# A change to a kernel

A Trainium2 kernel in Tile. Each change is traced through the code before it is run; then its result is given, and at the end why.

## The inputs

From the reference program:

~~~python
D_MODEL = 2048
BATCH = 1
SEQ = 512
DEPTH = 1
CHUNK = 64
PLE_DIM = 256
EPS = 1e-6
A_HEADS = 8
A_HEAD_DIM = 128
A_WIDTH = A_HEADS * A_HEAD_DIM
IDX_HEADS = 16
IDX_DIM = 64
TOPK_MAX = 256
R_HEADS = 8
R_KEY_DIM = 128
R_VAL_DIM = 128
R_WIDTH = R_HEADS * R_VAL_DIM
ROPE_BASE = 10000.0
N_BUCKETS = 32
MAX_DISTANCE = 128
SPLITS = (A_WIDTH, A_WIDTH, A_WIDTH, A_WIDTH,
          IDX_HEADS * IDX_DIM, IDX_DIM, IDX_HEADS,
          R_HEADS * R_KEY_DIM, R_HEADS * R_KEY_DIM,
          R_WIDTH, R_WIDTH,
          D_MODEL, D_MODEL)
IN_WIDTH = int(sum(SPLITS))
SPLIT_POINTS = tuple(int(s) for s in np.cumsum(SPLITS)[:-1])
kernel_name = 'hybrid_dsa_retention_gated_block'
_drawn_inputs = setup_inputs
def setup_inputs(seed: int = 0) -> dict:
    key = jax.random.key(seed)
    ks = jax.random.split(key, 14)
    f32 = jnp.float32
    x = jax.random.normal(ks[0], (BATCH, SEQ, D_MODEL), f32)
    p = jax.random.normal(ks[1], (DEPTH, BATCH, SEQ, PLE_DIM), f32)
    offsets = jax.random.randint(ks[2], (BATCH, 1), 0, 64) * CHUNK
    positions = (offsets + jnp.arange(SEQ)[None, :]).astype(jnp.int32)
    w_in = jax.random.normal(ks[3], (DEPTH, D_MODEL, IN_WIDTH), f32) * D_MODEL ** -0.5
    norm_gain = 1.0 + 0.02 * jax.random.normal(ks[4], (DEPTH, D_MODEL), f32)
    w_a_out = jax.random.normal(ks[5], (DEPTH, A_WIDTH, D_MODEL), f32) * A_WIDTH ** -0.5
    w_b_out = jax.random.normal(ks[6], (DEPTH, R_WIDTH, D_MODEL), f32) * R_WIDTH ** -0.5
    w_o = jax.random.normal(ks[7], (DEPTH, D_MODEL, D_MODEL), f32) * D_MODEL ** -0.5
    ret_gn_gain = 1.0 + 0.02 * jax.random.normal(ks[8], (DEPTH, R_WIDTH), f32)
    w_ple = jax.random.normal(ks[9], (DEPTH, PLE_DIM, D_MODEL), f32) * PLE_DIM ** -0.5
    w_ple_gate = jax.random.normal(ks[10], (DEPTH, D_MODEL, D_MODEL), f32) * D_MODEL ** -0.5
    rel_bias = 0.5 * jax.random.normal(ks[11], (N_BUCKETS, A_HEADS), f32)
    final_gain = 1.0 + 0.02 * jax.random.normal(ks[12], (D_MODEL,), f32)
    return {'x': x, 'p': p, 'positions': positions, 'w_in': w_in, 'norm_gain': norm_gain,
            'w_a_out': w_a_out, 'w_b_out': w_b_out, 'w_o': w_o, 'ret_gn_gain': ret_gn_gain,
            'w_ple': w_ple, 'w_ple_gate': w_ple_gate, 'rel_bias': rel_bias,
            'final_gain': final_gain}
def setup_inputs(seed=0):
    import zlib
    import numpy as np
    out = dict(_drawn_inputs(seed))
    spreads = {}
    factors = {'norm_gain': 4.383, 'ret_gn_gain': 8.0, 'rel_bias': 3.247, 'final_gain': 2.908}
    for name, (base, spread) in spreads.items():
        noise = np.random.default_rng([zlib.crc32(name.encode()), seed]).standard_normal(out[name].shape)
        drawn = base * np.exp(spread * noise) if base else spread * noise
        out[name] = __import__('jax').numpy.asarray(drawn.astype(out[name].dtype))
    for name, factor in factors.items():
        out[name] = (out[name] * factor).astype(out[name].dtype)
    return out
~~~

## The kernel

This version passes the check below. Parts that the changes do not touch are left out, as marked.

~~~python
import collections
import contextlib
import heapq
import math
import concourse.bass as bass
import concourse.tile as tile
from concourse import mybir
F32 = mybir.dt.float32
F32R = mybir.dt.float32r
BF = mybir.dt.bfloat16
HF = mybir.dt.float16
I32 = mybir.dt.int32
AF = mybir.ActivationFunctionType
OP = mybir.AluOpType
L = 512
D = 2048
KT = D // 128
NH = 8
# ... lines 19 to 29 left out
def block_kernel(tc, xT, pT, posb, posq, w_in, w_v, w_k, w_a, w_b, w_o, w_ple, w_gate,
                 w_gt, w_pt, fgb, tab, xg, cst, dec, out, out_a, out_b):
    nc = tc.nc
    pe, dve, act, pool, sp = nc.tensor, nc.vector, nc.scalar, nc.gpsimd, nc.sync
    with contextlib.ExitStack() as ctx:
        cp = ctx.enter_context(tc.tile_pool(name="consts", bufs=1))
        up = ctx.enter_context(tc.tile_pool(name="slots", bufs=U_BUFS))
        bp = ctx.enter_context(tc.tile_pool(name="big", bufs=BIG_BUFS))
        wp = ctx.enter_context(tc.tile_pool(name="weights", bufs=W_BUFS))
        sm = ctx.enter_context(tc.tile_pool(name="small", bufs=8))
        pp = ctx.enter_context(tc.tile_pool(name="psum", bufs=8, space=bass.MemoryType.PSUM))
        dp = ctx.enter_context(tc.tile_pool(name="dram", bufs=1, space=bass.MemoryType.DRAM))
        if MANUAL:
            ctx.enter_context(tc.manual_schedule())
        def U(name, dt=F32):
            return up.tile([128, L], dt, name=name, tag="u")
        def B(name, dt=F32):
            return bp.tile([128, 1280], dt, name=name, tag="b")
        def P(name):
            return pp.tile([128, L], F32, name=name, tag="p")
        def S(name, n):
            return sm.tile([128, n], F32, name=name, tag=f"s{n}")
        def tok(t):
            return slice(128 * t, 128 * t + 128)
        raws = []
        units = []
        loaded = {}
        raw_tiles = {}
        unfinished = {}
        state = {"raw": 0, "split": 0, "rate": BG_RATE}
        in_raws = set()
        def raw(src, k0, nk, cols, plus=None):
            raws.append((src, k0, nk, cols, plus))
            return len(raws) - 1
        def block(src, chunks, cols=128):
            ids, k0 = [], 0
            for nk in chunks:
                ids.append(len(units))
# ... lines 68 to 86 stand in the diff
                i = state["raw"]
# ... lines 88 to 93 stand in the diff
                raw_tiles[i] = t
                if plus is not None:
                    add_block(i, plus)
                state["raw"] += 1
        def split_to(n):
            while state["split"] < min(n, len(units)):
                i = state["split"]
                load_to(i + 1)
                r, plus, nk, cols = units[i]
# ... lines 103 to 109 stand in the diff
                    h, l = (U(n, F32R).rearrange("p (a c) -> p a c", c=cols) for n in ("wh4", "wl4"))
                else:
                    h, l = (view(wp.tile([128, 8, 128], F32R, name=n, tag=n), nk, cols) for n in ("wh", "wl"))
                if i == 0:
                    dve.tensor_copy(h, raw)
                else:
                    act.activation(h, raw, AF.Copy)
                def rest(r=r, plus=plus, l=l, raw=raw, h=h):
                    if unfinished.pop(r, None) is None:
                        return
                    dve.tensor_sub(l, raw, h.bitcast(F32))
                    if isinstance(plus, int):
                        dve.tensor_add(raw, raw, view(raw_tiles[plus], nk, cols))
                    elif plus is not None:
                        add_block(r, plus)
                unfinished[r] = rest
                later(1 if i else 0, rest)
                loaded[i] = (h, l)
                state["split"] += 1
        todo = collections.deque()
        bg = collections.deque()
        soon = []
        tick = [0, 0]
        def later(n, f):
            if n <= 0:
                return f()
            tick[1] += 1
            heapq.heappush(soon, (tick[0] + n, tick[1], f))
        def step():
# ... lines 139 to 141 left out
            f = todo.popleft() if todo else None
            if f is not None:
                f()
            elif bg and tick[0] % state["rate"] == 0:
                bg.popleft()()
        def drain():
            while todo or soon:
                step()
        def ksteps(ids):
            return [(i, k) for i in ids for k in range(units[i][2])]
        def gemms(jobs, ahead=None, order=None, each=None):
            pss = [P(j[4]) for j in jobs]
            seqs = [ksteps(j[0]) for j in jobs]
            late = order is not None
            order = order or range(len(seqs[0]))
            for s in order:
# ... lines 158 to 165 stand in the diff
                    pe.matmul(o, h[:, k, w], a, start=(s == order[0]), stop=False)
                    pe.matmul(o, h[:, k, w], b, start=False, stop=False)
                    pe.matmul(o, l[:, k, w], a, start=False, stop=(s == order[-1]))
                    step()
                if each is not None:
                    each(s)
            return pss
        ALL = slice(0, L)
        def gemm(ids, parts, name, c=ALL, order=None):
            return gemms([(ids, slice(0, 128), parts, c, name)], order=order)[0]
        LO, HI = slice(0, 256), slice(256, 512)
        def alt(t, q):
            return t.rearrange("p (a s c) -> p a s c", s=2, c=64)[:, :, 0 if q == LO else 1, :]
        def fit(t, like):
            return t.rearrange("p (a c) -> p a c", c=like.shape[2]) if len(like.shape) == 3 else t
        PRODUCTS = ("s3", "a11", "a12", "s4", "s2", "a22", "s1")
        def gemm_pair(ids, X, done, late=False, each=None, e_raw=False, order=range(8), wide=256):
            p, v, q, r = (P("ps_" + n)[:, 0:2 * wide] for n in ("p", "v", "q", "r"))
            E = {}
            def copy(n, src):
                if not e_raw:
                    E[n] = U(n)[:, 0:2 * wide]
                else:
                    j = ("pv", "e1", "e2", "e3").index(n)
                    if j % 2 == 0:
                        E["t", j // 2] = wp.tile([128, 2, 512], F32, name="e", tag="wraw", bufs=RAW_BUFS)
                    E[n] = E["t", j // 2][:, j % 2, :]
                act.activation(E[n], src, AF.Copy)
            def out(f, x, y, i, c):
                t = U("e_t")[:, 0:2 * wide]
                f(t, x, y)
                done(t[:, 0:wide], t[:, wide:], i, c)
            def last():
                copy("e3", p)
                out(dve.tensor_sub, p, E["pv"], 1, HI)
                out(dve.tensor_add, r, E["e3"], 1, LO)
            after = {
                0: lambda: copy("pv", v),
                1: lambda: copy("e1", p),
                2: lambda: out(dve.tensor_sub, q, E["e1"], 0, LO),
                4: lambda: copy("e2", p),
                5: lambda: out(dve.tensor_sub, v, E["e2"], 0, HI),
                6: last,
            }
            banks = (v, p, q, r, p, v, p)
            runs = [(n, order, True) for n in range(7)]
            if late:
                runs[0:2] = [(n, range(7), False) for n in (0, 1)] + [(n, (7,), True) for n in (0, 1)]
            count = 0
# ... lines 215 to 222 stand in the diff
                    for k in ks:
                        x, to = X[PRODUCTS[n]][k], o
                        if part:
                            x, to = x[:, 256 - wide:256], o[:, 0:wide]
                        elif wide < 256:
                            x = x.rearrange("p (a c) -> p a c", a=2)[:, :, 256 - wide:]
                            to = o.rearrange("p (a c) -> p a c", a=2)
                        pe.matmul(to, w[:, k], x, start=(n < 4 and part == parts[0] and k == order[0]),
                                  stop=(part == parts[1] and k == order[-1]), skip_group_check=True)
                        count += 1
                        if count % 2 == 0:
                            step()
                if end and n in after:
                    after[n]()
                if end and each is not None:
                    each(n)
        def divide(t, src, sign):
            h, l = fit(t[:, LO], src), fit(t[:, HI], src)
            act.activation(h, src, AF.Copy, scale=sign)
            if sign > 0:
                dve.tensor_sub(l, src, h.bitcast(F32))
            else:
                dve.scalar_tensor_tensor(l, src, sign, h.bitcast(F32), op0=OP.mult, op1=OP.subtract)
        def combos(lo, hi, name, keep=None, early=False, half=lambda t, q: t[:, q]):
            X = {n: [None] * 8 for n in PRODUCTS}
            T = {}
            def parts(n, k, src, sign=1.0):
# ... lines 250 to 253 left out
                divide(t, src, sign)
                if to is None:
# ... lines 256 to 258 left out
            def sums(k):
                x, y = lo(k), hi(k)
                t1, t2 = T[k] = U("t1"), U("t2")
                x1, x2, y1, y2 = (half(t, q) for t in (x, y) for q in (LO, HI))
                c11, c12, c21, c22 = (fit(t[:, q], x1) for t in (t1, t2) for q in (LO, HI))
                dve.tensor_sub(c21, x1, x2)
                dve.tensor_sub(c12, x2, y2)
                dve.tensor_sub(c11, x1, c12)
                dve.tensor_sub(c22, y1, c11)
            def one(k, i):
                at = keep and keep("t1", k)
                if i <= 0 and k not in T:
                    sums(k)
                    if at is not None:
                        later(6, lambda t=T[k][0]: sp.dma_start(at, t))
                if i == (0 if early else 1):
                    parts("a11", k, half(lo(k), LO), -1.0)
                if i == 1:
                    parts("a12", k, half(hi(k), LO))
                if i == (1 if early or at is not None else 0):
                    parts("s3", k, T[k][1][:, LO])
                if i == 1 and at is not None:
                    parts("s4", k, T.pop(k)[1][:, HI])
                    return
                if i == 2:
                    parts("s1", k, T[k][0][:, HI])
                    parts("s2", k, T[k][0][:, LO])
                if i == 3:
                    parts("s4", k, T.pop(k)[1][:, HI])
                    parts("a22", k, half(hi(k), HI))
# ... lines 289 to 293 left out
        u_rv = [block(w_v[0], (1,) * 4 + (2,) * 6, 512)]
        u_rv.append(block(w_k[0], (3,) * 4 + (2,) * 2, 296))
        u_iq = [block(col(IQ, m), K8) for m in range(0, IQ_PLAIN)]
        u_rv.append(block(w_k[1], (3,) * 4 + (2,) * 2, 296))
        pairs = []
        def pair(kind, n, a, b):
            pairs.append((kind, n, block_pair(a, b)))
        for h in range(0, NH, 2):
            pair("av", h, col(AV, h), col(AV, h + 1))
            m = IQ_PLAIN + h
            if m < 8:
                pair("iq", m, col(IQ, m), col(IQ, m + 1))
        for h in range(NH + G_FIRST // 2):
            for n in (2 * h, 2 * h + 1):
                if h >= G_FIRST // 2 and n == 2 * h:
                    j = h - G_FIRST // 2
                    pair("r", j, col(RQ, j), col(RK, j))
                if n < 16:
                    g, m = ((GB, 2 * n), (GA, 2 * n - 16))[n >= 8]
                    pair("g", n, col(g, m), col(g, m + 1))
        u_rz = [block_pair(col(RZ, m), col(RZ, m + 1)) for m in range(0, NH, 2)]
# ... lines 315 to 321 stand in the diff
        u_p = [block(w_ple[:, 8 * q:8 * q + 8], (8,)) for q in range(MF // 4)]
        u_e = [block_pair(w_gate[m], w_gate[m + 1]) for m in range(0, MF, 2)]
        u_t = block(w_gt[0], (2,) * 3 + (1,) * 10, 512), block(w_pt[0], (1, 1), 512)
        in_raws.update(u_t[0][3:3 + IN_RAWS])
        g_sb = cp.tile([128, 40], F32, name="g_sb")
        ng, fg, gn = g_sb[:, 0:16], g_sb[:, 16:32], g_sb[:, 32:40]
        xs = []
        for k in range(KT):
            if k in (1, 2, 3, 4, 6, 8, 10, 12, 14):
                load_to(state["raw"] + 1)
            if k == 0:
                first = B("xg")[:, 0:552]
                sp.dma_start(first, xg)
                pool.tensor_copy(g_sb, first[:, 512:552])
                xs.append(first[:, 0:512])
            elif k < 10:
                t = U("xk")
                sp.dma_start(t, xT[:, k, :])
                xs.append(t)
            elif k % 2 == 0:
# ... lines 342 to 358 left out
        def rms_acc(src, k, c=ALL):
            i = k % 2
            if acc[i] is None:
                if i == 0 or acc_b[0] is None:
                    acc_b[0] = B("acc")
                acc[i] = acc_b[0][:, L * i:L * i + L]
                act.activation(acc[i][:, c], src, AF.Square)
            else:
                sq = U("sq")
                act.activation(sq[:, c], src, AF.Square)
# ... lines 369 to 375 left out
        def x_split(k):
            h = U("hh", F32R)
            l = U("hl", F32R)
            g = ng[:, k:k + 1] if k else first[:, 512:513]
            act.activation(h, xs[k], AF.Copy, scale=g)
            dve.scalar_tensor_tensor(l, xs[k], g, h.bitcast(F32), op0=OP.mult, op1=OP.subtract)
            hparts.append((h, l))
        def rstd_nat(name, ts=range(NT)):
# ... lines 384 to 388 left out
            dve.tensor_scalar(r[:, c], ps[:, c], 1.0 / D, EPS, op0=OP.mult, op1=OP.add)
            pool.tensor_tensor(r[:, c], r[:, c], mhalf[:, c], op=OP.pow)
# ... lines 391 to 399 left out
        split_to(1)
# ... lines 401 to 403 left out
        split_to(2)
# ... lines 405 to 430 left out
        def f_keys1():
# ... lines 432 to 439 left out
            dve.tensor_scalar(krs, kmv.rearrange("p (t c) -> p t c", c=2)[:, :, 1], EPS, None, op0=OP.add)
            pool.tensor_tensor(krs, krs, mhalf[:, 0:NT], op=OP.pow)
            R["k"] = kmv, krs
        def f_keys2():
            kmv, krs = R["k"]
            kd = U("kd")
            for t in range(NT):
                for s in range(2):
                    dve.tensor_scalar(kd[:, 128 * t + 64 * s:128 * t + 64 * s + 64], R["vk"][t][:, 0:64],
                                      kmv[:, 2 * t:2 * t + 1], krs[:, t:t + 1], op0=OP.subtract, op1=OP.mult)
            R["kd"] = kd
            del R["vk"]
# ... lines 452 to 468 left out
        def f_pos():
            rel_i = U("rel_i", I32)
            pool.tensor_tensor(rel_i, pos_i, pos_i[:, 0:1].to_broadcast([128, L]), op=OP.subtract)
            dve.tensor_copy(relf, rel_i)
            pool.tensor_tensor(posq_i, posq_i, pos_i[:, 0:1].to_broadcast([128, 128]), op=OP.subtract)
            dve.tensor_copy(thr, posq_i)
            dve.tensor_scalar(thr, thr, tb[:, 64:65], None, op0=OP.add)
# ... lines 476 to 479 left out
            dve.tensor_scalar(both[:, 32:64], dl, -1.0, None, op0=OP.mult)
            dve.max(m8, both)
            R["big"] = m8[:, 0:1]
        def f_table(i):
# ... lines 484 to 486 left out
            else:
                m8, s, dl = S("m8", 8), S("up", 8)[:, 0:1], R["dl"]
                dve.max(m8, R["pb"][:, 0:128])
                dve.tensor_scalar(back, m8[:, 0:1], 1e-30, 2.0 ** -14, op0=OP.max, op1=OP.mult)
                dve.reciprocal(s, back)
                dve.tensor_scalar(dl, dl, s, None, op0=OP.mult)
# ... lines 493 to 495 left out
        def f_angle(i):
# ... lines 497 to 501 left out
            elif i == 1:
                dve.tensor_scalar(ang, ang, invf, None, op0=OP.mult)
            elif i == 2:
                dve.tensor_scalar(kk, ang, TWO_PI_INV, ROUND, op0=OP.mult, op1=OP.add)
            elif i == 3:
                dve.tensor_scalar(kk, kk, ROUND, None, op0=OP.subtract)
            elif i < 8:
                dve.scalar_tensor_tensor(ang, kk, -(PI_A, PI_B, PI_C, PI_D)[i - 4], ang, op0=OP.mult, op1=OP.add)
            elif i == 8:
                dve.tensor_scalar(ang, ang, PI_CLAMP, -PI_CLAMP, op0=OP.min, op1=OP.max)
                R.pop("kk")
            elif i == 9:
                R["st"] = U("st")
                act.activation(R["st"], ang, AF.Sin)
            elif i == 10:
                dve.scalar_tensor_tensor(ang, ang, -1.0, ang, op0=OP.mult, op1=OP.max)
            elif i == 11:
                dve.tensor_scalar(R["st"][0:64, :], R["st"][0:64, :], -1.0, None, op0=OP.mult)
# ... lines 520 to 522 left out
        def index_score(n, lhsT, t):
# ... lines 524 to 534 left out
            if n == 0:
                dve.tensor_scalar(a, rl[:, :ln], wq[:, t, n:n + 1], None, op0=OP.mult)
            else:
                dve.scalar_tensor_tensor(a, rl[:, :ln], wq[:, t, n:n + 1], a, op0=OP.mult, op1=OP.add)
        def index_tile(m, ix):
            for s in range(2):
                for t in range(1, NT):
                    bg.append(lambda s=s, t=t: index_score(2 * m + s, ix[s], t))
        AWAY = PRODUCTS[X_STAY:]
# ... lines 544 to 550 left out
        def xn_norm(k):
            for i in (k, k + 8):
                dve.scalar_tensor_tensor(xn[i], xn[i], ng[:, i:i + 1], R["b"], op0=OP.mult, op1=OP.mult)
        Xh, h_step = combos(lambda k: xn[k], lambda k: xn[k + 8], "h", lambda n, k: x_at.get((n, k)), True, alt)
        def x_build(k):
            if k == 0:
                bg.append(lambda: xn_norm(0))
            if k < 7:
                bg.append(lambda: xn_load(k + 1))
            bg.extend([lambda i=i: h_step(k, i) for i in range(X_STEPS - 1)])
            if k < 7:
                bg.append(lambda: xn_norm(k + 1))
            bg.append(lambda: h_step(k, X_STEPS - 1))
        def values(ids, width, each=lambda s: None, late=0):
            pss = [P("ps_vn")[:, 0:width] for _ in range(NT)]
            seq = ksteps(ids)
            for s, (i, k) in enumerate(seq):
                if k == 0:
                    split_to(i + AHEAD)
                    load_to(i + AHEAD + LOADS)
                h, l = loaded[i]
                a, b = hparts[s]
                runs = [((a, h), (a, l), (b, h))] if s >= late else [((a, h),), ((a, l),), ((b, h),)]
                n = 0
                for run in runs:
                    for t in range(NT):
                        for x, w in run:
                            pe.matmul(pss[t], x[:, tok(t)], w[:, k], start=(s == 0 and n < NT * len(run) and x is a and w is h),
                                      stop=(s == KT - 1 and x is b))
# ... lines 580 to 585 left out
        def values_store(c0, pss):
            for t, ps in enumerate(pss):
# ... lines 588 to 590 left out
                act.dma_start(rd[t, :, c0:c0 + n], v)
        N3 = [None] * 3
        for k in range(2, KT + 1):
            if k < KT:
                todo.append(lambda k=k: x_split(k))
# ... lines 596 to 601 left out
        values_store(0, values(u_rv[0], 512, late=2))
# ... lines 603 to 615 left out
        def topk_round(t, last):
# ... lines 617 to 620 left out
            if last:
                dve.tensor_scalar(a, a, -3.3e38, NEG, op0=OP.is_gt, op1=OP.mult)
        scr = dp.tile([128, NH, 1280], F32, name="scr")
# ... lines 624 to 628 left out
        def bias_mask(b, i):
# ... lines 630 to 634 left out
            dve.tensor_scalar(bias_e[b][:, ln * i:ln * i + ln], relf[:, :ln], thr[:, q:q + 1], None, op0=OP.is_ge)
        def bias_mm(b):
            t, gs = b
            ln = 128 * (t + 1)
            mk = bias_e.pop(b)
# ... lines 640 to 647 left out
        def bias_out(b, ps):
# ... lines 649 to 653 left out
            ap = [[1280, 16 * NH], [16 * NH * 1280, n], [1, ln]]
            dst = bass.AP(tensor=scr.tensor, offset=scr.offset + 16 * NH * (gs[0] % 8) * 1280 + TOFF[t], ap=ap)
            src = e[:, :ln * n].rearrange("p (n c) -> p n c", c=ln)
            later(6 + 2 * STORE_LAG, lambda: sp.dma_start(dst, src))
# ... lines 658 to 663 left out
        rounds = collections.deque(lambda r=r, t=t: topk_round(t, r == 15) for r in range(16) for t in range(1, NT))
        rounds.append(mask_store)
        behind = collections.deque()
        def aside(f):
            if len(behind) % ROUND_GAP == 0 and rounds:
                behind.append(rounds.popleft())
            behind.append(f)
        for _ in range(ROUNDS_FIRST):
            behind.append(rounds.popleft())
# ... lines 673 to 680 left out
        def split(src, name, lag=0):
            h = U(name + "h", F32R)
            l = U(name + "l", F32R)
            later(lag, lambda: act.activation(h, src, AF.Copy))
            later(lag and lag + 1, lambda: dve.tensor_sub(l, src, h.bitcast(F32)))
            return h, l
# ... lines 687 to 690 left out
        yd, bd, od, zd = (dp.tile([NH, 128, L], F32, name=n) for n in ("yd", "bd", "od", "zd"))
        vd = dp.tile([NH, 128, L + 384], F32, name="vd")
        def retention(h):
# ... lines 694 to 730 left out
            def turn(src, n):
                ps = P("ps_t")
                for t in range(n):
                    pe.transpose(ps[:, tok(t)], src[:, tok(t)], ident)
# ... lines 735 to 741 left out
            def states(i):
# ... lines 743 to 746 left out
                elif i == 1:
                    E["s"] = U("state")
                    act.activation(E["s"][:, 0:128], E["ps"][:, 0:128], AF.Copy)
                else:
                    for t in (1, 2):
                        dve.scalar_tensor_tensor(E["s"][:, tok(t)], E["s"][:, tok(t - 1)], g128, E["ps"][:, tok(t)],
                                                 op0=OP.mult, op1=OP.add)
# ... lines 754 to 762 left out
            def norm():
# ... lines 764 to 769 left out
                dve.tensor_scalar(rs, mv.rearrange("p (t c) -> p t c", c=2)[:, :, 1], EPS, None, op0=OP.add)
                pool.tensor_tensor(rs, rs, mhalf[:, 0:NT], op=OP.pow)
                E["rs"] = rs
            def scale():
                mv, rs = E["mv"], E["rs"]
                yn = U("yn")
                for t in range(NT):
                    dve.tensor_scalar(yn[:, tok(t)], E["py"][:, tok(t)], mv[:, 2 * t:2 * t + 1], rs[:, t:t + 1],
                                      op0=OP.subtract, op1=OP.mult)
# ... lines 779 to 791 left out
        x_wanted = collections.deque(x_at)
        def x_load(count):
            while x_wanted and count:
                n, k = x_wanted.popleft()
# ... lines 796 to 805 left out
        sgb, sga, mbs = (dp.tile([16, 128, L], F32, name=n) for n in ("sgb", "sga", "mbs"))
        def gate_pair(ids, finish, wide=256, adder=None):
            t = B("go")
            outs = [t[:, 0:512], t[:, 512:1024]]
            have = [0, 0]
            def done(c0, c1, i, q):
                o = outs[i]
                to = alt(o, q)[:, 4 - wide // 64:, :]
                (adder or dve).tensor_add(to, fit(c0, to), fit(c1, to))
                have[i] += 1
                if have[i] == 2:
                    later(1, lambda: finish(i, o))
            gemm_pair(ids, Xh, done, wide=wide)
        def to(dst, func):
            def finish(i, o):
                act.activation(o, o, func)
                act.dma_start(dst[i], o)
            return finish
# ... lines 824 to 833 left out
        for kind, n, u in pairs:
            if kind == "av" and n == 0:
                for i in range(13):
                    later(ANGLE_AT + ANGLE_GAP * i, lambda i=i: f_angle(i))
            if kind == "av":
                gate_pair(u, lambda i, o, n=n: later(13, lambda: values_turn(n + i, o)))
            elif kind == "iq":
                gate_pair(u, lambda i, o, n=n: later(8, lambda: index_tile(n + i, iq_split(o))), 192)
            elif kind == "r":
                gate_pair(u, retention(n))
            else:
                d, m = ((sgb, 2 * n), (sga, 2 * n - 16))[n >= 8]
                if n == 0:
                    bg.append(f_masks)
                    bg.extend(behind)
                elif n == G_FIRST:
# ... lines 850 to 864 left out
        def attention_head(h):
# ... lines 866 to 871 left out
            def mask():
                pool.dma_start(out=E["bm"], in_=mnd, accum_op=OP.add)
# ... lines 874 to 877 left out
            def done(c0, c1, i, q):
                n = ("aq", "ak")[i]
                first = n not in E
                if first:
                    E[n] = U(n)
                o = alt(E[n], q)
                dve.tensor_add(o, fit(c0, o), fit(c1, o))
                if not first:
                    later(1, lambda: parts(n))
            def parts(n):
                if n == "aq":
                    act.activation(E[n], E[n], AF.Copy, scale=128.0 ** -0.5)
                E[n + "s"] = split(E[n], n, 1)
            def logits(t):
# ... lines 892 to 898 left out
                dve.tensor_tensor_reduce(out=lg, in0=ps[:, :ln], in1=lg, scale=1.0, scalar=-3e38,
                                         op0=OP.add, op1=OP.max, accum_out=mx[:, t:t + 1])
            def exps():
                nm = S("nm", 4)
                dve.tensor_scalar(nm, mx, -1.0, None, op0=OP.mult)
# ... lines 904 to 906 left out
            def normalize():
                ri = S("ri", 4)
                dve.reciprocal(ri, sums)
                for t in range(NT):
                    lg = E["bm"][:, TOFF[t]:TOFF[t] + 128 * (t + 1)]
                    if t == NT - 1:
                        dve.tensor_scalar(lg, lg, ri[:, t:t + 1], None, op0=OP.mult)
# ... lines 914 to 953 left out
            steps += [(28, exps), (34, normalize)]
            steps += [(50, lambda i=i: turn(i)) for i in range(3)]
            steps += [(n, lambda i=i: high(i)) for i, n in enumerate((52, 52, 54))]
            steps += [(n, lambda i=i: low(i)) for i, n in enumerate((54, 54, 56))]
            steps += [(n, lambda i=i: outs(i)) for i, n in enumerate((65, 65, 69, 69))]
            steps += [(73 + STORE_LAG // 2, store)]
            return done, steps
        for n in range(Z_FIRST):
            gate_pair(u_az[n], to(zd[2 * n:2 * n + 2], AF.Silu), adder=pool)
        assert not bg, len(bg)
        for h in range(NH):
            done, steps = attention_head(h)
            for n, f in steps:
# ... lines 967 to 976 stand in the diff
            sp.dma_start(z, zd[h])
            later(25, lambda: pool.tensor_mul(z, z, t))
            later(29, lambda: aparts.append(split(z, "a", 1)))
        for n in range(Z_FIRST, NH // 2):
            if n == NH // 2 - 1:
# ... lines 982 to 1004 stand in the diff
            t = B("sm")
            s, o = t[:, 0:512], t[:, 512:1024]
            sp.dma_start(s, sga[m])
            sp.dma_start(o, mbs[m])
            merged[m] = o
            pw = gemm(u_wa[m], aparts, "ps_w")
            dve.tensor_mul(s, pw, s)
            dve.tensor_add(o, o, s)
            if m >= 8:
                todo.extend([lambda k=m - 8, i=i: x_step(k, i) for i in range(X_STEPS)])
        rt = {}
        rparts = [None] * 16
        pparts = []
        rr = dp.tile([16, 128, L], F32, name="rr")
        rq = dp.tile([3 * R_KEPT, 128, L], F32, name="rq")
        RAW = {"a11": -1.0, "a12": 1.0, "a22": 1.0, "s2": 1.0, "s1": 1.0}
        BOTH = {"a12": ("a22", lambda k: rr[8 + k]), "s2": ("s1", lambda k: r_at["t1", k])}
        r_at = {(n, k): rq[R_KEPT * i + k] for i, n in enumerate(("s3", "s4", "t1")) for k in range(R_KEPT)}
        r_at.update(((n, k), "again") for n in RAW for k in range(R_KEPT))
# ... lines 1024 to 1027 left out
        def r_parts(k, gap):
            for i in range(2 if k < R_KEPT else X_STEPS):
                todo.append(lambda i=i: r_step(k, i))
                todo.extend([None] * gap)
        def r_load(n, k):
            m, src = BOTH.get(n, (n, lambda k: r_at[n, k]))
            Xr[m][k] = t = U("r" + m, F32R)
            if n == "a11":
                sp.dma_start(t[:, HI].bitcast(F32), rr[k][:, LO])
            else:
                sp.dma_start(t.bitcast(F32), src(k))
        def r_loads(n):
            if PRODUCTS[n] not in ("a22", "s1"):
                for k in range(R_KEPT):
                    later((43 if n == 4 else 9) + k, lambda k=k: r_load(PRODUCTS[n], k))
        def p_load(k):
            t = U("pk")
            sp.dma_start(t, pT[:, k, :])
            later(22, lambda: pparts.append(split(t, "p", 1)))
        for m in range(8):
            x2 = B("x2")
            xc = x2[:, 0:512], x2[:, 512:1024]
# ... lines 1050 to 1052 left out
            def done(c0, c1, i, q, xc=xc, e=pool if m < 7 else dve):
                dve.tensor_add(c0, c0, c1)
                e.tensor_add(xc[i][:, q], xc[i][:, q], c0)
            if m:
# ... lines 1057 to 1059 left out
                todo.append(lambda m=m: r_store(m - 1))
# ... lines 1061 to 1066 left out
            gemm_pair(u_d[m], Xm, done, late=(m == 0), each=r_loads if m == 7 else None)
        def r_divide(n, lo, hi):
            for k in range(lo, hi):
                if n in BOTH:
                    Xr[n][k] = U("r" + n, F32R)
                    divide(Xr[n][k], Xr[BOTH[n][0]][k][:, LO].bitcast(F32), RAW[n])
                else:
                    divide(Xr[n][k], Xr[n][k][:, HI].bitcast(F32), RAW[n])
        def r_divides(n, each):
            todo.extend(lambda k=k: r_divide(n, k, min(k + each, R_KEPT)) for k in range(0, R_KEPT, each))
        todo.append(lambda: r_step(7, -1))
        r_divides("a11", 2)
        r_parts(5, 0)
        r_parts(7, 0)
        r_divides("a12", 2)
        todo.extend([None] * R_GAP)
        todo.append(lambda: r_store(7))
        for n in ("s2", "a22", "s1"):
# ... lines 1085 to 1088 left out
        for m in range(MF):
            i = u_p[m // 4][0]
            if m % 4 == 0:
                split_to(i + AHEAD)
                load_to(i + AHEAD + LOADS)
# ... lines 1094 to 1104 left out
            else:
                if m == Y_APART:
                    ypair[m // 2] = B("y2")
                t = ypair[m // 2][:, L * (m % 2):L * (m % 2) + L]
            act.activation(t, ps, AF.Copy)
            pws.append(t)
        ys = {}
        A, C3 = slice(0, 384), slice(384, 512)
        def finish_y(m, s, r, late):
            if m < Y_APART + 2:
                y = pws[m]
            else:
                if m % 2 == 0:
                    ypair[m // 2] = B("y2")
# ... lines 1119 to 1121 left out
            later(late, lambda: rms_acc(y, m))
            later(late + 1, lambda: act.activation(y, y, AF.Copy, scale=fg[:, m:m + 1]))
            ys[m] = y
        def r_again(k, big):
            t = B("rl") if big else None
            src = (t[:, 0:L], t[:, L:2 * L]) if big else (U("rl"), U("rl"))
            for i in range(2):
                sp.dma_start(src[i], rr[k + i])
            return src
        def r_split(m, src):
            rparts[m] = split(src, "r", 1)
        def r_back(m):
            if m < MF:
                src = r_again(m, False)
            else:
                ypair[m // 2] = t = B("y2")
                src = t[:, 0:L], t[:, L:2 * L]
                for i in range(2):
                    sp.dma_start(src[i], rr[m + i])
                ys[m], ys[m + 1] = src
            for i in range(2):
                later(R_BACK + 4 * i, lambda i=i: r_split(m + i, src[i]))
        for n in range(MF // 2):
# ... lines 1145 to 1147 left out
            have = [0, 0]
            def done(c0, c1, i, q, n=n, outs=outs, rl=rl, have=have):
                o = outs[i]
                dve.tensor_add(o[:, q], c0, c1)
                have[i] += 1
                if have[i] == 2:
                    later(5, lambda: act.activation(o, o, AF.Sigmoid))
                    later(8 if n < MF // 2 - 1 or i == 0 else 6, lambda: finish_y(
                        2 * n + i, o, rl["r"][i], 13 if n < MF // 2 - 1 or i else 24))
            later(20, lambda n=n, rl=rl: rl.update(r=r_again(2 * n, True)))
# ... lines 1158 to 1160 left out
            gemm_pair(u_e[n], Xr, done, e_raw=True, order=range(8) if n else (5, 6, 7, 0, 1, 2, 3, 4))
# ... lines 1162 to 1167 left out
        def b_rms():
            ps = P("ps_mb")
            pe.matmul(ps[:, 0:1], acc[0][:, C3], ones[:, 0:1], start=True, stop=True)
            dve.tensor_scalar(r3[:, 2:3], ps[:, 0:1], 1.0 / D, EPS, op0=OP.mult, op1=OP.add)
# ... lines 1172 to 1179 left out
        def wide(ids, parts, pss, ms, natural, steps=None, ahead=0):
            seq = ksteps(ids)
            for s in steps or range(len(seq)):
                i, k = seq[s]
                if k == 0:
                    split_to(i + AHEAD + ahead)
                    load_to(i + AHEAD + LOADS)
# ... lines 1187 to 1189 left out
                first, last = s == 0, s == len(seq) - 1
                for ps, j in zip(pss, ms):
                    if natural:
                        pe.matmul(ps, a, h[:, k], start=first, stop=False)
                        pe.matmul(ps, a, l[:, k], start=False, stop=False)
                        pe.matmul(ps, b, h[:, k], start=False, stop=last)
                    else:
                        pe.matmul(ps[:, A], h[:, k, tok(j)], a, start=first, stop=False)
# ... lines 1198 to 1204 left out
        for j in range(4):
            wide(u_t[0], rparts, [pgs[j]], [j], False, range(LAST_K, KT), 3)
            s = U("sg")
# ... lines 1208 to 1221 left out
        def a_out(m):
# ... lines 1223 to 1226 left out
            elif m % 2:
# ... lines 1228 to 1234 left out
        s = U("sg")
# ... lines 1236 to 1249 left out
        for q in range(MF // 4):
# ... lines 1251 to 1253 left out
            turned.append(ps)
# ... lines 1255 to 1261 left out
        for k in range(2):
            dve.scalar_tensor_tensor(e, r3[:, k:k + 1], 1.0 / D, e, op0=OP.mult, op1=OP.add)
        rl = cp.tile([128, 1], F32, name="rl")
        pool.tensor_tensor(rl, e, mhalf[:, 0:1], op=OP.pow)
# ... lines 1266 to 1268 left out
        dve.tensor_scalar(s, s, rl, None, op0=OP.mult)
        dve.tensor_scalar(o[1], turned[1], rl, None, op0=OP.mult)
# ... lines 1271 to 1276 left out
W_BUFS = 3
RAW_BUFS = 7
R_KEPT = 5
R_GAP = 16
R_BACK = 16
R_BACK_AT = [9 + 7 * j for j in range(6)] + [62, 66]
Y_APART = 8
IN_RAWS = 2
LAST_K = 13
AHEAD = 3
LOADS = 5
BG_RATE = 4
BG_RATES = (3, 3, 4, 10, 8, 9)
IQ_PLAIN = 2
G_FIRST = 2
X_STAY = 3
K_AWAY = 4
X_EARLY = 5
# ... lines 1295 to 1300 stand in the diff
ANGLE_AT, ANGLE_GAP = 4, 5
WARM = 8
MANUAL = True
THR = [None, -90, -63, -45, -31, -22, -15, -11, -7, -6, -5, -4, -3, -2, -1, 0,
       1, 2, 3, 4, 5, 6, 7, 8, 12, 16, 23, 32, 46, 64, 91]
ROW = [15, 14, 13, 12, 11, 10, 9, 8, 7, 6, 5, 4, 3, 2, 1, 0,
       17, 18, 19, 20, 21, 22, 23, 24, 25, 26, 27, 28, 29, 30, 31]
def _layout(x, p, positions, w_in, norm_gain, w_a_out, w_b_out, w_o, ret_gn_gain,
            w_ple, w_ple_gate, rel_bias, final_gain):
    import numpy as np
    f32 = np.float32
    def tiles(w, c=128):
        k, n = w.shape
        return np.ascontiguousarray(w.reshape(k // 128, 128, n // c, c).transpose(2, 1, 0, 3))
# ... lines 1315 to 1328 left out
    o["w_b"] = tiles(np.asarray(w_b_out)[0])
# ... lines 1330 to 1354 left out
    dec = np.zeros((128, NH, 257))
    for h in range(NH):
# ... lines 1357 to 1368 left out
def kernel(**inputs):
# ... lines 1370 to 1374 left out
    args = [nc.dram_tensor(n, a.shape, mybir.dt.from_np(a.dtype), kind="ExternalInput").ap()
            for n, a in arrays.items()]
    for n, shape in OUTS.items():
        args.append(nc.dram_tensor(n, shape, F32, kind="ExternalOutput").ap())
# ... lines 1379 to 1382 left out
~~~

## The check

Each version is built for the chip and then run in the instruction-level simulator with its race detector on. The run must end, and the outputs must be finite and agree with the reference within bounds. A version can fail by a data race, a semaphore race, a deadlock, NaN or inf, wrong values, a read of memory that it has not written, or a refusal by the build. The simulator fills memory that was never written with NaN and refuses most reads of bytes that still belong to an earlier tile. Tile gives a tile its slot at its first write; tiles of one tag take their slots in the order in which the code first writes them, while other ready work may be reordered; a deadlock over slots is found when the kernel is built.

## Change 1, to the kernel above

~~~diff
--- before.py
+++ after.py
@@ -68,19 +68,47 @@
                 units.append((raw(src, k0, nk, cols), None, nk, cols))
                 k0 += nk
             return ids
-        def block_pair(s1, s2):
-            b11, b12, b21, b22 = (s1, 0), (s2, 0), (s1, 8), (s2, 8)
+        def block_pair(s1, s2, nk=8):
+            b11, b12, b21, b22 = (s1, 0), (s2, 0), (s1, nk), (s2, nk)
             first = len(units)
-            t = raw(*b12, 8, 128, b22)
-            w11, w21, w22 = (raw(*b, 8, 128) for b in (b11, b21, b22))
+            t = raw(*b12, nk, 128, b22)
+            w11, w21, w22 = (raw(*b, nk, 128) for b in (b11, b21, b22))
             for r, plus in ((t, b11), (w11, b12), (w21, None), (w22, None), (t, w21), (t, None), (w11, None)):
-                units.append((r, plus, 8, 128))
+                units.append((r, plus, nk, 128))
+            if nk < 8:
+                half_raws.update((t, w11, w21, w22))
+                half_units.update(range(first, first + 7))
             return list(range(first, first + 7))
+        half_raws, half_units = set(), set()
+        open_tiles = {}
+        def shared(kind, dt, tag, bufs=None):
+            t = open_tiles.pop(kind, None)
+            if t is not None:
+                return t[:, 4:8, :]
+            more = {} if bufs is None else {"bufs": bufs}
+            t = open_tiles[kind] = wp.tile([128, 8, 128], dt, name=tag, tag=tag, **more)
+            return t[:, 0:4, :]
+        def load_reach(i):
+            n = i + AHEAD + LOADS
+            if any(i + d in half_units for d in range(AHEAD)):
+                n = max(n, min(i + HALF_LOADS, max(half_units) + 3))
+            return n
+        def reach(i):
+            if all(i + d not in half_units for d in range(AHEAD)):
+                return AHEAD
+            groups = []
+            for n in range(i, len(units)):
+                g = ("h", min(half_units) + (n - min(half_units)) // 2 * 2) if n in half_units else n
+                if g not in groups:
+                    groups.append(g)
+                if len(groups) > W_BUFS:
+                    return n - i
+            return AHEAD
         def view(t, nk, cols):
             return t.rearrange("p a c -> p (a c)")[:, 0:nk * cols].rearrange("p (a c) -> p a c", c=cols)
         def add_block(r, b):
             src, k0 = b
-            pool.dma_start(out=raw_tiles[r], in_=src[:, k0:k0 + 8, :], accum_op=OP.add)
+            pool.dma_start(out=raw_tiles[r], in_=src[:, k0:k0 + raws[r][2], :], accum_op=OP.add)
         def load_to(n):
             need = max((u[0] for u in units[:n]), default=-1) + 1
             while state["raw"] < need:
@@ -88,6 +116,8 @@
                 src, k0, nk, cols, plus = raws[i]
                 if nk * cols <= L and i < 4:
                     t = U("wraw4").rearrange("p (a c) -> p a c", c=128)
+                elif i in half_raws:
+                    t = shared("raw", F32, "wraw", RAW_BUFS)
                 else:
                     t = wp.tile([128, 8, 128], F32, name="wraw", tag="wraw", bufs=RAW_BUFS)
                 sp.dma_start(view(t, nk, cols), src[:, k0:k0 + nk, :])
@@ -103,7 +133,9 @@
                 if r in unfinished:
                     unfinished[r]()
                 raw = view(raw_tiles[r], nk, cols)
-                if i in in_raws:
+                if i in half_units:
+                    h, l = (shared(n, F32R, n) for n in ("wh", "wl"))
+                elif i in in_raws:
                     t = wp.tile([128, 2, 512], F32R, name="whl", tag="wraw", bufs=RAW_BUFS)
                     h, l = t[:, 0:1], t[:, 1:2]
                 elif nk * cols == L:
@@ -158,8 +190,8 @@
                 for ps, seq, (_, w, parts, c, _) in zip(pss, seqs, jobs):
                     i, k = seq[s]
                     if k == 0:
-                        split_to(i + (ahead or AHEAD) - (late and s > 0))
-                        load_to(i + AHEAD + LOADS)
+                        split_to(i + (ahead or reach(i)) - (late and s > 0))
+                        load_to(load_reach(i))
                     h, l = loaded[i]
                     a, b = parts[s][0][:, c], parts[s][1][:, c]
                     o = ps[:w.stop - w.start, c]
@@ -215,8 +247,8 @@
             for n, ks, end in runs:
                 i, o = ids[n], banks[n]
                 if ks[0] == order[0]:
-                    split_to(i + AHEAD - (late and n == 1))
-                    load_to(i + AHEAD + LOADS)
+                    split_to(i + reach(i) - (late and n == 1))
+                    load_to(load_reach(i))
                 parts = (1, 0) if n in (4, 6) or n == 1 and not late else (0, 1)
                 for part in parts:
                     w = loaded[i][part]
@@ -315,7 +347,12 @@
         u_az = [block_pair(col(AZ, h), col(AZ, h + 1)) for h in range(0, 2 * Z_FIRST, 2)]
         u_qk = [block_pair(col(AQ, h), col(AK, h)) for h in range(NH)]
         u_az += [block_pair(col(AZ, h), col(AZ, h + 1)) for h in range(2 * Z_FIRST, NH, 2)]
-        u_wb = [block(w_b[m], (8,)) for m in range(16)]
+        u_wb = {}
+        for m in range(16):
+            if m < B_PAIRS or m >= B_PAIRS + 8:
+                u_wb[m] = block(w_b[m], (8,))
+            elif m % 2 == 0:
+                u_wb[m] = block_pair(w_b[m], w_b[m + 1], 4)
         PAIRED = [m + 8 * i for m in range(8) for i in range(2)]
         u_wa = {m: block(w_a[m], (8,)) for m in PAIRED}
         u_d = [block_pair(w_o[m], w_o[m + 8]) for m in range(8)]
@@ -967,10 +1004,39 @@
                 later(PAIR_STEPS + n, f)
             gemm_pair(u_qk[h], Xh, done)
         bparts = []
+        bk = {}
+        Xb = {n: [None] * 4 for n in PRODUCTS}
+        bt = {}
+        def b_step(k, i):
+            x, y = bk[k], bk[k + 4]
+            x1, x2, y1, y2 = (t[:, q] for t in (x, y) for q in (LO, HI))
+            def part(n, src, sign=1.0):
+                Xb[n][k] = U("b" + n, F32R)
+                divide(Xb[n][k], src, sign)
+            if i == 0:
+                t1, t2 = bt[k] = U("t1"), U("t2")
+                c11, c12, c21, c22 = (t[:, q] for t in (t1, t2) for q in (LO, HI))
+                pool.tensor_sub(c21, x1, x2)
+                pool.tensor_sub(c12, x2, y2)
+                pool.tensor_sub(c11, x1, c12)
+                pool.tensor_sub(c22, y1, c11)
+            elif i == 1:
+                part("a11", x1, -1.0)
+                part("a12", y1)
+            elif i == 2:
+                part("a22", y2)
+                part("s3", bt[k][1][:, LO])
+            elif i == 3:
+                part("s1", bt[k][0][:, HI])
+                part("s2", bt[k][0][:, LO])
+            else:
+                part("s4", bt.pop(k)[1][:, HI])
+                del bk[k], bk[k + 4]
         def b_load(h):
             t = U("bk")
             sp.dma_start(t, bd[h])
-            later(25, lambda: bparts.append(split(t, "b", 1)))
+            bk[h] = t
+            later(25 if h < 5 else 44 - 3 * h + 4 * (h - 5), lambda: bparts.append(split(t, "b", 1)))
         def a_load(h):
             t, z = U("ak"), U("z")
             sp.dma_start(t, od[h])
@@ -982,23 +1048,45 @@
                 for h in range(NH):
                     later(4 + 3 * h, lambda h=h: b_load(h))
             gate_pair(u_az[n], to(zd[2 * n:2 * n + 2], AF.Silu), adder=pool)
-        gates = collections.deque()
+        gates = {}
         def gate_load(m):
             if m < 16:
-                gates.append(U("sg"))
-                sp.dma_start(gates[-1], sgb[m])
+                gates[m] = U("sg")
+                sp.dma_start(gates[m], sgb[m])
         gate_load(0)
         gate_load(1)
         def project_b(m):
             gate_load(m + 2)
             pw = gemm(u_wb[m], bparts, "ps_w")
-            s = gates.popleft()
+            s = gates.pop(m)
             dve.tensor_mul(s, pw, s)
             later(4, lambda: sp.dma_start(mbs[m], s))
-        for h in range(NH):
-            later(30 + 8 * h, lambda h=h: a_load(h))
+        def project_two(m):
+            t = U("bo"), U("bo")
+            have = [0, 0]
+            def finish(i):
+                s = gates.pop(m + i)
+                dve.tensor_mul(s, t[i], s)
+                later(8, lambda: sp.dma_start(mbs[m + i], s))
+            def done(c0, c1, i, q):
+                pool.tensor_add(t[i][:, q], c0, c1)
+                have[i] += 1
+                if have[i] == 2:
+                    later(8, lambda: finish(i))
+            gate_load(m + 2)
+            gate_load(m + 3)
+            gemm_pair(u_wb[m], Xb, done, order=range(4))
+        for j in range(4):
+            for i in range(5):
+                later(2 + 10 * j + 2 * i + (i > 0), lambda j=j, i=i: b_step(j, i))
         for m in range(16):
-            project_b(m)
+            if m < B_PAIRS or m >= B_PAIRS + 8:
+                project_b(m)
+            elif m % 2 == 0:
+                if m == B_PAIRS + 4:
+                    for h in range(NH):
+                        later(11 + 4 * h, lambda h=h: a_load(h))
+                project_two(m)
         merged = {}
         Xm, x_step = combos(lambda k: merged[k], lambda k: merged[k + 8], "m")
         for m in PAIRED:
@@ -1295,6 +1383,8 @@
 X_RATES = (0,) * 8 + (1,) * 4 + (2,) * 4
 ROUNDS_FIRST = 0
 PAIR_STEPS = 56
+B_PAIRS = 6
+HALF_LOADS = 14
 Z_FIRST = 3
 ROUND_GAP = 11
 STORE_LAG = 16
~~~

### Trace

1. The diff, hunk by hunk.
 - `block_pair` gets `nk`. `half_raws`, `half_units`, `shared`, `load_reach` and `reach` are new, and `add_block` slices by `raws[r][2]`.
 - `load_to` and `split_to`: half raws and half units take 4-row halves of `wraw`, `wh` and `wl` tiles.
 - `gemms` and `gemm_pair`: the split and load distances now come from `reach` and `load_reach`.
 - `u_wb`: m=0..5 and 14,15 stay single; m=6,8,10,12 become pairs with nk=4.
 - `b_step`, `Xb` and `bk` are new, with new `b_load` delays (tag u).
 - `gates` becomes a dict and `project_two` is new; `a_load` moves to m==10.
 - Constants `B_PAIRS` = 6 and `HALF_LOADS` = 14.

2. Shapes of half units. `w_b[m]` is read in rows 0..3 and 4..7, [128,4,128] each. Does `nk * cols == L` (4*128 = 512) send half units to `wh4` tiles of tag u? No: `if i in half_units` is tested first. In `load_to`, `i < 4` excludes these raws. `add_block` writes `raw_tiles[r]` [128,4,128] from `src[:, k0:k0+4, :]`; full raws still give 8. Shapes agree.

3. Parity of shared tiles. There are four pairs, so 28 half units and 16 half raws, both even. Units are created in the order consumed (m 0..5, 6, 8, 10, 12, 14, 15), so no `open_tiles` entry is left half used. Seven units per pair means the group (F+6, F+7) straddles two pairs, F being the first half unit. `reach` counts groups from `min(half_units)`, so it uses the same parity.

4. Can `wh`/`wl` (3 slots) deadlock?
 - i=F-3: none of F-3..F-1 is half, so it splits up to F.
 - i=F-2: groups F-2, F-1, (F,F+1); reach 4.
 - i=F-1: F-1, (F,F+1), (F+2,F+3); reach 5.
 - i=F: three groups, reach 6. i=F+1: reach 5. i=F+2: reach 6, to F+8.
 - Last: i=F+26 gives (26,27), 28, 29, so reach 4; i=F+27 gives 3.
 At each call the window covers exactly three slots, and every earlier group's matmuls are already issued. A forced `unfinished[r]()`, such as unit F+5 forcing F+4, can reorder first writes of `wl` only inside the window. No slot wait points forward.

5. Can `wraw` (7 slots) deadlock? Per pair the tiles are A=(t,w11), freed once unit 6 is split, and B=(w21,w22), freed once unit 4's `rest` runs. At i=F-1, `load_reach` gives max(F+7, F+13), so pairs 0 and 1: 4 tiles. At i=F+2 the load reaches F+16: A0, B0, A1, B1, A2. At i=F+6 pairs 1 and 2 are live. At i=F+20 the load is capped at F+30: A3, B3 and two full tiles. At i=F+27 it reaches F+35 with splits to F+30: 5 full tiles, which is AHEAD to AHEAD+LOADS. Never above 7.

6. Are the raw updates ordered? Unit 0 leaves t += b11 for unit 4, unit 1 leaves w11 += b12 for unit 6, unit 4 adds w21 for unit 5. Splitting a raw again runs its pending `rest` first, and `raw_tiles[w21]` is loaded because unit 2 precedes unit 4. The pool DMA and the later activation touch the same tile bytes, so Tile orders them; the Trainium skill asks for a completion wait between an accumulating DMA and another access, which that dependency supplies.

7. Algebra of `b_step` against `combos`. Both form c21=x1-x2, c12=x2-y2, c11=x1-c12, c22=y1-c11. s3=c21, s4=c22, s1=c12, s2=c11, a11=-x1, a12=y1, a22=y2: the same assignment. `lo` is bk[k] and `hi` is bk[k+4], matching weight rows 0..3 and 4..7. Output i=0 is column block m, i=1 is m+1, with plain LO/HI halves as in the `u_d` use. Values agree.

8. Timing of `b_load`. Let T0 be the start of the last `u_az` pair. It issues 7*2*8 = 112 matmuls, 56 steps, ending at T1=T0+56. Loads come at T0+4..T0+25. `bparts` appends at T0+29,32,35,38,41, then 48, 52, 56, so in head order. Is head 7's split late for `project_b(0)`? Its activation comes at T0+57 and its subtraction at T0+58, while `parts[7]` is used at about T0+63. Closed.

9. `Xb` before its first read. `b_step` runs from T1+2 to T1+41 (j=3, i=4). Six `project_b` take 48 steps, so `project_two(6)` starts at T1+48. With order=range(4), k is 0..3, start falls at k==0 and stop at k==3. All 28 entries exist by then.

10. Gates and `mbs`. `project_b(4)` and `(5)` load gates 6 and 7; m=6 loads 8,9; m=12 loads 14,15. `pop(m+i)` finds each. A `project_two` takes 56 matmuls, 28 steps. Counted from the start of m=10, m=12 ends at 56, its last store issues near 72, and m=14,15 end at 72. `mbs[13]` is read late in PAIRED, so the store precedes the read in program order.

11. `a_load` at 11+4h gives loads at 11..39, multiplies at 36..64 and `aparts` at 40..68, with splits done by 70. The first use is at 72, so all eight entries exist. The od store of head 7 comes around T0+81, well before.

12. Slots of tag u. `U_BUFS` stands in left-out lines. Near tick 30 after m=10 starts: Xb 28, bparts 16, ak/z about 10 to 12, gates 6, bo 2, which is 62 to 64. The unchanged merge phase holds seven k of Xm (49) plus aparts 16, which is 65, along with temporaries. At T0 the held bk tiles take slots while Xh frees 8 every 8 ticks. The new peak seems no higher, but the margin cannot be formed exactly.

13. Engines and banks. `pool.tensor_sub` and `pool.tensor_add` touch only SBUF tiles (t1, t2, bk, e_t, bo); the Trainium skill's PSUM page bars GpSimd from PSUM, and none of these is there. The PSUM subtractions stay on `dve`. A pair takes four of eight banks, and the next pair the other four.

14. Weighing. The riskiest new access is the shared half tile in `wh`/`wl`, whose slot reuse is bounded by `if len(groups) > W_BUFS`. The only remaining doubt is a slot shortage of tag u, which would show as a deadlock at build; the count sits below what the unchanged phase needs. The forecast is that the version passes.

Verdict before the run: it passes the check (chance of passing: 80 in 100).

### Result

The version read memory that it had not written, or went out of bounds.

~~~text
RuntimeError: Attempt to read data for sbuf tensor wl_12732 (id: 2065) accessed memory that's potentially conflicting with
  - wl_12564 (line 144, 
~~~

## Trying a fix

The message, cut after `(line 144, `, says that a read through wl_12732 met bytes still held by wl_12564, so part of the newer `wl` tile was never written. With F the first half unit, `reach` returns 5 at i=F-1 and 6 at i=F, so one `split_to` call splits F+4 and F+5, both on raw `t`. F+5 forces F+4's `rest`, then stores its own in `unfinished[r]`. The timer of F+4 then pops that entry, redoes F+4's subtraction and addition on changed bytes, and F+5's `rest` later returns early. F+18 and F+19 meet the same way. The change's `split_to(i + reach(i) - (late and n == 1))` sets this off. Each `rest` must run once and never consume another unit's entry; marking the unit keeps the wider window.

~~~diff
--- before.py
+++ after.py
@@ -57,4 +57,5 @@
         raw_tiles = {}
         unfinished = {}
+        rested = set()
         state = {"raw": 0, "split": 0, "rate": BG_RATE}
         in_raws = set()
@@ -147,7 +148,9 @@
                 else:
                     act.activation(h, raw, AF.Copy)
-                def rest(r=r, plus=plus, l=l, raw=raw, h=h):
-                    if unfinished.pop(r, None) is None:
+                def rest(r=r, plus=plus, l=l, raw=raw, h=h, i=i):
+                    if i in rested:
                         return
+                    rested.add(i)
+                    unfinished.pop(r, None)
                     dve.tensor_sub(l, raw, h.bitcast(F32))
                     if isinstance(plus, int):
~~~

The stale timer of F+4 now finds its unit in `rested` and returns, leaving F+5's entry for its own timer; both low halves are written once, before their matmuls, and raw `t` receives `w21` once. No tile, slot or delay is added. What may have been hidden is a shortage of tag `u` slots, though the build already went through, or a value or ordering fault in the new pairs. The algebra and windows recounted give none, so passing is likely. Chance of passing: 85 in 100.

The patched version passed the check.

The run confirms that one execution of `rest` per unit is enough for the check; a chip was not tried. The patch cures the fault: F+5's subtraction is issued and F+4's is not repeated. It adds no order and gives up no overlap or part of the change. The wider `reach` window stays. The pass also removes the doubt about tag `u` slots at build, though it measures no margin there. No other printed place needs the mend.

## Why change 1 failed

The rule: a closure that can be called twice needs a guard that no other closure can renew before the second call. Its own identity, here the unit, serves; a key such as the raw, which several units share, serves only while the second call comes before another unit stores its entry. With fixed `AHEAD`, steps stood between the two splits of `t`, so the first timer had fired. A chip would be harmed: F+5 would multiply stale bytes, and the rerun overwrites F+4's `l` with a value that includes `w21`. Not run.

The trace in hindsight. Step 6 stopped short. "Splitting a raw again runs its pending `rest` first" is true, but `later(1 if i else 0, rest)` has also queued the same closure, and its second call was never followed.

Step 4 had the numbers: split to F+4 at F-1, to F+6 at F, and even "unit F+5 forcing F+4". It treated this only as a reordering of slot writes.

In the passing kernel the `late` run does split two units together, but they are the `w22` unit and the `(t, w21)` unit, whose raws differ.

Step 14 named the shared half tile in `wh`/`wl` as riskiest, but closed it on slot counts and did not ask who writes its second half. Its other doubt, a shortage of tag `u` slots, did not come true: the patched version passed.

To carry over. When a change lets one call prepare several units ahead, check each deferred closure that can also be forced early: run its queued second call by hand against a "pending" table keyed by something two units share.
